# A change to a kernel

A Trainium2 kernel in Tile. Each change is traced through the code before it is run; then its result is given, and at the end why.

## The inputs

From the reference program:

~~~python
D_MODEL = 1024
BATCH = 1
SEQ = 2048
DEPTH = 1
N_MIXERS = 2
D_RNN = 1280
LRU_BLOCKS = 16
LRU_BLOCK_W = D_RNN // LRU_BLOCKS
CONV_W = 4
LRU_C = 8.0
N_HEADS = 16
N_KV_HEADS = 4
HEAD_DIM = 64
GROUP = N_HEADS // N_KV_HEADS
WINDOW = 128
ATT_BLOCK = WINDOW
Q_DIM = N_HEADS * HEAD_DIM
KV_DIM = N_KV_HEADS * HEAD_DIM
QKV_DIM = Q_DIM + 2 * KV_DIM
N_GROUPS = 4
EXPERTS_PER_GROUP = 8
N_EXPERTS = N_GROUPS * EXPERTS_PER_GROUP
TOP_K = 2
D_EXPERT = 512
MOE_BLOCK = 128
ALPHA = (2 * DEPTH) ** 0.25
BETA = (8 * DEPTH) ** -0.25
LN_EPS = 1e-5
N_REC_LAYERS = (DEPTH + N_MIXERS - 1) // N_MIXERS
N_ATT_LAYERS = DEPTH // N_MIXERS
kernel_name = 'hybrid_rglru_swa_sink_alibi_hmoe'
~~~

The reference program's inputs, by name, type and shape:

~~~text
x: float32 [1, 2048, 1024]
rec_w_in: float32 [1, 1024, 2560]
rec_conv_w: float32 [1, 4, 1280]
rec_conv_b: float32 [1, 1280]
rec_w_r: float32 [1, 16, 80, 80]
rec_b_r: float32 [1, 1280]
rec_w_i: float32 [1, 16, 80, 80]
rec_b_i: float32 [1, 1280]
rec_lambda: float32 [1, 1280]
rec_w_out: float32 [1, 1280, 1024]
att_w_qkv: float32 [0, 1024, 1536]
att_sinks: float32 [0, 16]
att_w_o: float32 [0, 1024, 1024]
moe_w_group: float32 [1, 1024, 4]
moe_b_group: float32 [1, 4]
moe_w_expert: float32 [1, 1024, 32]
moe_b_expert: float32 [1, 32]
moe_w1: float32 [1, 32, 1024, 512]
moe_w3: float32 [1, 32, 1024, 512]
moe_w2: float32 [1, 32, 512, 1024]
ln_g: float32 [1, 2, 1024]
ln_b: float32 [1, 2, 1024]
~~~

## The kernel

This version passes the check below. Parts that the changes do not touch are left out, as marked.

~~~python
from contextlib import ExitStack
import concourse.bass as bass
import concourse.tile as tile
from concourse import mybir
from concourse.masks import make_identity
F32 = mybir.dt.float32
F16 = mybir.dt.float16
I32 = mybir.dt.int32
U32 = mybir.dt.uint32
AF = mybir.ActivationFunctionType
OP = mybir.AluOpType
AX = mybir.AxisListType
PSUM = bass.MemoryType.PSUM
P = 128
S = 2048
D = 1024
KD = D // P
R = 1280
NT = R // P
TC = 512
CH = [(0, 512), (512, 512), (1024, 512), (1536, 256), (1792, 256)]
# ... lines 22 to 29 left out
NE = 32
NG = 4
EG = 8
F = 512
KF = F // P
NTOK = S // P
TE = S + P
RX = 1.0 / ALPHA
XQ = 4
LOGIT_PAD = -1e30
STATIC = 2
# ... lines 41 to 50 stand in the diff
NOV = 64
ON_POOL = range(1, 24, 3)
SPARE = (10, 11)
PASSES = ((0, 0), (0, 1), (1, 0))
def sides(j):
    lo = (P * j) // BW * BW
    hi = -(-(P * (j + 1)) // BW) * BW
    out = []
    if lo < P * j:
        out.append((j - 1, lo - P * (j - 1), P))
    if hi > P * (j + 1):
        out.append((j + 1, 0, hi - P * (j + 1)))
    return out
NSIDE = [sum(b - a for _, a, b in sides(j)) for j in range(NT)]
WIDE = [j for j in range(NT) if 3 * NSIDE[j] > P]
# ... lines 66 to 74 left out
class Buf:
    def __init__(b, tag):
        b.tag, b.left, b.taken, b.free = tag, 0, False, 0.0
class Plan:
    LAT = {"PE": 0.25, "ACT": 0.2, "DVE": 0.2, "SP": 1.0, "POOL": 1.0, "-": 0.0}
    PRE = {"SP": 0.65, "POOL": 1.6}
# ... lines 81 to 85 left out
    def __init__(s, slots):
        s.slots, s.ops, s.last, s.fence = slots, [], {}, 0.0
    def op(s, eng, us, emit, after=(), behind=(), dma=0.0, uses=(), want=1e9, table=None, kind=None, alt=None, fence=None):
        o = Plan.Op()
        o.eng, o.us, o.emit, o.dma, o.want, o.table = eng, us, emit, dma, want, table
        o.alt, o.fence = alt, fence
        o.after, o.behind, o.uses = list(after), list(behind), list(uses)
        if kind:
            if kind in s.last:
                o.behind.append(s.last[kind])
            s.last[kind] = o
        for b in o.uses:
            b.left += 1
        o.next, o.start, o.end, o.i = [], None, None, len(s.ops)
        for a in o.after + o.behind:
            a.next.append(o)
        s.ops.append(o)
        return o
    def ready(s, o, free):
        t = s.fence if o.fence == "r" else 0.0
        for a in o.behind:
            if a.start is None:
                return None
            t = max(t, a.start)
        for a in o.after:
            if a.end is None:
                return None
            t = max(t, a.end + (0.02 if a.eng == o.eng and not a.dma else s.LAT[a.eng]))
        n = {}
        for b in o.uses:
            if not b.taken:
                k = n[b.tag] = n.get(b.tag, -1) + 1
                f = free[b.tag][k] if k < len(free[b.tag]) else None
                if not isinstance(f, float):
# ... lines 120 to 122 left out
    def run(s):
        for o in reversed(s.ops):
            for n in o.next:
                w = n.want - o.us
                if o in n.after:
                    w -= s.LAT[o.eng] + (o.dma + s.PRE[o.eng] if o.dma else 0.0)
                o.want = min(o.want, w)
        wait = {e: sorted((o for o in s.ops if o.eng == e or o.alt and o.alt[0] == e), key=lambda o: (o.want, o.i)) for e in s.LAT}
        idle = dict.fromkeys(s.LAT, 0.0)
        free = {t: [0.0] * n for t, n in s.slots.items()}
        order, dma, table = [], 0.0, None
        while any(wait.values()):
            best = None
            for e in wait:
                top = None
                for o in wait[e][:80]:
# ... lines 139 to 141 left out
                    if t is None:
                        continue
                    t = max(t, idle[e])
                    if o.dma:
                        t = max(t, dma - s.AHEAD)
                    w = o.want
                    if o.table and not (table and table in o.table):
                        w += 3 * s.SWITCH
                    if top is None or (t, w) < top[:2] and not (w > top[1] + s.FAR and t + s.LONG * o.us > top[0]):
                        top = (t, w, o)
                if top and (best is None or top[0] < best[0]):
# ... lines 153 to 157 left out
            if e != o.eng:
                o.eng, o.us = o.alt
            o.start = t
            if o.table and not (table and table in o.table):
                table = o.table[0]
                t += s.SWITCH
            o.end = idle[o.eng] = t + o.us
            if o.dma:
                dma = o.end = max(dma, o.end + s.PRE[o.eng]) + o.dma
            if o.fence == "w":
                s.fence = max(s.fence, o.end + s.LAT[o.eng])
            for b in o.uses:
# ... lines 170 to 173 left out
                b.free = max(b.free, o.end + s.LAT[o.eng])
                if not b.left:
                    free[b.tag] = [b.free if x is b else x for x in free[b.tag]]
            order.append(o)
# ... lines 178 to 182 left out
def plan_setup(tc, io, k, cst):
    nc, plan = tc.nc, k.plan
# ... lines 185 to 189 left out
    k.before = t([P, P], F16, "before")
    k.earlier = t([NE, NE], F32, "earlier")
    k.ones = t([P, P], F16, "ones")
    k.rows = t([P, NTOK, 2, 4], I32, "rows")
# ... lines 194 to 199 left out
    k.pcol = t([P, 1], F32, "pcol")
# ... lines 201 to 205 left out
    k.due = t([P, NE], F32, "due")
# ... lines 207 to 214 left out
    def pool():
# ... lines 216 to 218 left out
        iota(k.iota32, [[1, NE]], 0, 0)
        iota(k.dif, [[1, P]], 0, -1)
        iota(k.pcol, [[1, 1]], 0, 1)
        iota(k.steps, [[P, NTOK]], 0, 0)
        for v, x in ((k.ones, 1.0), (k.rows, 0), (k.msum[:, 0], 0.0), (empty, 0), (empty[:, :, 1], 2 * S)):
            nc.gpsimd.memset(v, x)
        for j in range(2):
            for i in range(2):
                nc.gpsimd.iota(k.rows[:, :, j, i], pattern=[[P, NTOK]], base=0, channel_multiplier=1)
        for r in range(NE):
# ... lines 229 to 235 stand in the diff
            for g in range(P // w):
                nc.gpsimd.memset(k.part[w, n][g * w:(g + 1) * w], float(g))
    def derived():
        nc.gpsimd.tensor_copy(k.identh, k.ident)
        nc.gpsimd.tensor_scalar(k.before, k.dif, 0.0, None, op0=OP.is_gt)
        nc.gpsimd.tensor_scalar(k.earlier, k.dif[:NE, :NE], 0.0, None, op0=OP.is_lt)
        for b, i in ((k.bonus_row, k.iota32[:NE]), (k.bonus_col, k.pcol[:NE])):
            nc.gpsimd.tensor_scalar(b, i, -1.0, float(STATIC), op0=OP.mult, op1=OP.add)
            nc.gpsimd.tensor_scalar(b, b, 0.0, 2.0 * S, op0=OP.max, op1=OP.mult)
        for i, (w, n) in enumerate(kinds):
            if n < w:
                pc, sl = k.part[w, n], part[:, i, 2:3]
                for g in range(P // w):
                    rows = slice(g * w, (g + 1) * w)
                    nc.gpsimd.tensor_scalar(sl[rows], k.pcol[rows], float(g * w + n), 2.0 * S * P / w, op0=OP.is_ge,
                                            op1=OP.mult)
                nc.gpsimd.tensor_add(pc[:, 1:2], pc[:, 1:2], sl)
    def tables():
        tv = k.table.rearrange("(p a b) w -> p a (b w)", p=P, b=32)
        nc.sync.dma_start(tv, empty.rearrange("p b w -> p (b w)")[:, None, :].to_broadcast([P, tv.shape[1], P]))
    def router():
        nc.sync.dma_start(k.wrt, io["w_rt"])
        row = io["b_rt"]
        nc.sync.dma_start(k.brt, bass.AP(tensor=row.tensor, offset=row.offset, ap=[[0, P], [1, 40]]))
    a = plan.op("POOL", 12.0, pool, want=0.0)
    b = plan.op("POOL", 6.0, derived, [a], want=100.0)
    k.tables = plan.op("SP", 0.5, tables, [a], dma=4.0, want=120.0)
    k.router = plan.op("SP", 1.0, router, dma=0.5, want=110.0)
    k.set_up = [a, b]
EARLY = {"xraw": 2, "xt": 12, "wsp": 3, "xr": 1, "xc": 3, "xs": 3, "ge": 3, "nb": 2, "tg": 4, "ta": 2,
         "th": 2}
LATE = {"y": 10, "row": 4, "exs": 1, "rxT": 1, "route": 3}
CHOOSE = 2.5
PS1 = {"mm": 2, "ri": 2, "o": 2, "rt": 2}
class Recurrence:
    def __init__(s, tc, io, k, early, late, big, eps, lps):
        s.tc, s.nc, s.io, s.k, s.plan = tc, tc.nc, io, k, k.plan
# ... lines 273 to 283 left out
    def op(s, eng, us, emit, *a, late=False, big=False, kind=None, **kw):
        o = s.plan.op(eng, us, emit, *a, kind=kind or (eng, emit.__qualname__), **kw)
        if not late:
            s.early_ops.append(o)
        if big:
            s.big_ops.append(o)
        return o
    def vectors(s):
# ... lines 292 to 324 left out
        a = s.op("SP", 0.5, lambda: nc.sync.dma_start(vec, s.io["vec"]), dma=0.2)
        s.vec_ready = s.op("DVE", 0.5, scaled, [a])
        b = s.op("ACT", 0.4, exps, [a], table="e")
        b = s.op("DVE", 0.3, inverse, [b])
        s.decay_ready = s.op("POOL", 6.0, series, [b])
    def gate_weights(s):
# ... lines 331 to 335 left out
        for u0, u1 in ((0, 2), (2, 4), (4, NT)):
            sl, m = slice(u0, u1), u1 - u0
            for g, nm in ((0, "w_r"), (1, "w_i")):
                for side in (False, True):
                    raw, cell = Buf("row"), {}
# ... lines 341 to 345 left out
                    def lo(cell=cell, g=g, sl=sl, side=side, u0=u0, m=m):
                        raw = cell["raw"]
                        if not side:
                            nc.vector.scalar_tensor_tensor(wg[:, g, 1, sl], raw, WS, wg[:, g, 0, sl],
                                                           op0=OP.mult, op1=OP.subtract)
                            return
                        for i in range(m):
# ... lines 353 to 357 left out
                            nc.vector.scalar_tensor_tensor(o[p], raw[p, i], WS, wn[p, g, j],
                                                           op0=OP.mult, op1=OP.subtract)
                    a = s.op("SP", 0.5, load, dma=0.18 * m, uses=[raw])
# ... lines 361 to 364 left out
    def out_weights(s):
# ... lines 366 to 370 left out
        for j in range(NT):
            raw, cell = Buf("row"), {}
# ... lines 373 to 377 left out
            def lo(cell=cell, j=j):
                nc.vector.scalar_tensor_tensor(wo[:, 1, j], cell["raw"], WS, wo[:, 0, j], op0=OP.mult, op1=OP.subtract)
            a = s.op("SP", 0.5, load, dma=1.46, uses=[raw], late=True, kind="xrow")
# ... lines 381 to 383 left out
        def norms():
            for t, row in ((s.lng, s.io["ln_g"][0:1, :]), (s.lnb, s.io["ln_b"][0:1, :])):
                nc.sync.dma_start(t, bass.AP(tensor=row.tensor, offset=row.offset, ap=[[0, P], [1, D]]))
# ... lines 387 to 390 left out
        a = s.op("SP", 1.0, norms, dma=2.9, late=True)
        s.norm_ready = s.op("DVE", 1.2, scaled, [a], late=True)
    def load_x(s, c):
        nc = s.nc
        t0, n = CH[c]
        for d in range(KD):
            tag = "xraw" if c or d < 2 else "tg" if d < 6 else "ta"
            raw, xt, cell = Buf(tag), Buf("xt"), {}
# ... lines 399 to 410 left out
            a = s.op("SP", 0.5, load, dma=0.73 * n / TC, uses=[raw], kind="xraw")
            b = s.op("DVE" if c else "ACT", 0.4 * n / TC if c else act(n), hi, [a], uses=[raw, xt], kind="xhi")
            s.xt[c, d] = xt, [b, s.op("DVE", dve(n), lo, [b], uses=[raw, xt])]
    def load_w(s, c, j):
        nc = s.nc
        w, cell = Buf("wsp"), {}
# ... lines 417 to 422 left out
        def lo():
            t = s.tiles["w", c, j]
            nc.vector.scalar_tensor_tensor(t[:, 1], cell["raw"], WS, t[:, 0], op0=OP.mult, op1=OP.subtract)
# ... lines 426 to 430 left out
        if c:
            return w, [s.op("SP", 0.5, again, [s.kept[j]], dma=1.46, uses=[w], kind="whi")]
        raw = Buf("row")
        a = s.op("SP", 0.5, load, dma=1.46, uses=[raw], kind="wraw")
        b = s.op("ACT", act(D), hi, [a], uses=[raw, w], kind="whi")
        d = s.op("DVE", dve(D), lo, [b], uses=[raw, w])
        s.kept[j] = s.op("SP", 0.5, keep, [b, d], dma=1.46, uses=[w], kind="keep", want=s.at + 30.0)
        return w, [b, d]
    def group(s, c, q):
        n = TC // CH[c][1]
        return range(q * n, q * n + n)
    def halves(s, c, t, js):
        N = CH[c][1]
        return {j: t[..., i * N:(i + 1) * N] for i, j in enumerate(js)}
    def project(s, c, js, base, at):
        nc = s.nc
        p, us = Buf("mm"), 0.65 * CH[c][1] / TC
        for j in js:
# ... lines 449 to 451 left out
            for d0 in range(0, KD, n):
# ... lines 453 to 462 left out
                o = s.op("PE", us * n, mm, ws + [y for x in xs for y in x[1]], uses=[w, p] + [x[0] for x in xs],
                         want=at + us * d0, kind="proj")
# ... lines 465 to 467 left out
    def branch(s, c, js, at):
# ... lines 469 to 498 left out
        us = 2 * G * (0.08 + N / 787)
# ... lines 500 to 535 left out
    def gate(s, c, js, g, nb, nb_ops, at):
        nc, N = s.nc, CH[c][1]
        p, t, cell, out = Buf("ri"), Buf("tg"), {}, []
        for j, nb_op in zip(js, nb_ops):
# ... lines 540 to 557 left out
            us = (1.3 if j in WIDE else 0.87) * N / TC
# ... lines 559 to 561 left out
    def recur(s, c, js, at):
# ... lines 563 to 577 left out
        cut = lambda t: s.halves(c, t, js)
# ... lines 579 to 592 left out
        def root():
# ... lines 594 to 621 left out
        ys = [s.ys[sup, j] for j in js]
# ... lines 623 to 625 left out
    def out_tile(s, i, at):
# ... lines 627 to 629 left out
        row, st = Buf("row"), Buf("route")
# ... lines 631 to 652 left out
        def root():
# ... lines 654 to 657 left out
            nc.vector.scalar_tensor_tensor(z, z, cell["mv"][:, 0:1], s.lng, op0=OP.subtract, op1=OP.mult)
# ... lines 659 to 661 left out
            nc.vector.scalar_tensor_tensor(z, z, cell["sd"], s.lnb[:, h * 512:(h + 1) * 512], op0=OP.mult, op1=OP.add)
# ... lines 663 to 673 left out
        ys = [s.ys[c, j] for j in range(NT)]
# ... lines 675 to 693 left out
    def route(s, t, cell, x_ops, row, st, at):
# ... lines 695 to 750 left out
        def places():
# ... lines 752 to 756 left out
        def scatter(j):
            sc = nc.gpsimd.indirect_dma_start(
                out=k.table, out_offset=bass.IndirectOffsetOnAxis(ap=k.dest[:, t, j:j + 1], axis=0),
                in_=k.rows[:, t, j], in_offset=None, bounds_check=NE * TE - 1, oob_is_err=False)
            s.tc.declare_no_dep(sc.ins, group="scatter", reason="slots of different tokens differ")
            s.tc.add_to_no_dep_group("scatter", sc.ins)
        cs = []
        for h in range(2):
            p = Buf("rt")
            o = s.op("PE", 0.45, lambda h=h: transposes(h), [x_ops[h], *k.set_up], uses=[p, row, xT], want=at + 25.0,
                     kind="route", late=True)
            cs.append(s.op("ACT", 0.48, lambda h=h: copy(h), [o], uses=[p, xT], late=True, kind="rcopy"))
        before = []
        if t == FIRST:
            before = [s.room(k.chosen[-1], at + 20.0)]
        p = Buf("rt")
        o = s.op("PE", 1.64, logits, cs + [k.router], uses=[p, xT], want=at + 28.0, kind="route", late=True)
        c = s.op("DVE", CHOOSE, choose, [o, *before], uses=[p, st], late=True, kind="choose")
        k.chosen.append(c)
        m = s.op("DVE", 0.12, less, [c], uses=[st], late=True)
        e = s.op("ACT", 0.47, exps, [m], uses=[st], table="e", late=True)
        g = s.op("DVE", 0.66, gates, [e], uses=[st], late=True)
        p = Buf("rt")
        o = s.op("PE", 0.05, prefix, [c], uses=[p, st], want=at + 31.0, kind="route", late=True)
        d = s.op("DVE", 0.5, places, [o], uses=[p, st], late=True)
        for j in range(2):
            k.scattered.append(s.op("POOL", 1.05, lambda j=j: scatter(j), [d, g, k.tables], uses=[st], dma=0.1,
                                    want=at + 36.0, late=True, kind="scatter"))
    def room(s, last, at):
# ... lines 786 to 789 left out
        def fill():
            lack = s.l([1, STATIC], F32, "lack")
            nc.vector.tensor_scalar(lack, cell["n"], -1.0, float(P), op0=OP.mult, op1=OP.add)
            nc.vector.scalar_tensor_tensor(msum[:1, :STATIC], lack, 0.0, msum[:1, :STATIC], op0=OP.max, op1=OP.add)
        p = Buf("rt")
        o = s.op("PE", 0.1, count, [last], uses=[p], want=at, kind="route", late=True)
        return s.op("DVE", 0.15, fill, [o], uses=[p], late=True)
    def add(s, at):
        s.xt, s.xcs, s.ges, s.ys, s.kept, s.begun = {}, {}, {}, {}, {}, {}
# ... lines 799 to 802 left out
        for c, (t0, n) in enumerate(CH):
            f = n / TC
            s.load_x(c)
            groups = [s.group(c, q) for q in range(NT * n // TC)]
            us = [sum(2.6 if j in WIDE else 1.75 for j in js) * f for js in groups]
            for q, js in enumerate(groups):
# ... lines 809 to 812 left out
                if q:
                    s.recur(c, groups[q - 1], at)
                    at += us[q - 1]
# ... lines 816 to 819 left out
            at += us[-1]
# ... lines 821 to 824 left out
def plan_rank(s, k, at):
# ... lines 826 to 833 left out
    def rank():
        t = lambda shape, dtype, name: s.l(shape, dtype, name)
        row, col, gt, eq = t([NE, NE], F32, "rrow"), t([NE, 1], F32, "col"), t([NE, NE], F32, "gt"), t([NE, NE], F32, "eq")
# ... lines 837 to 839 left out
        nc.vector.tensor_scalar(gt, row, col, None, op0=OP.is_gt)
        nc.vector.scalar_tensor_tensor(eq, row, col, k.earlier, op0=OP.is_equal, op1=OP.mult)
        nc.vector.scalar_tensor_tensor(eq, gt, 1.0, eq, op0=OP.mult, op1=OP.add, accum_out=rk)
        nc.vector.tensor_scalar(k.R_, k.iota32[:NE], rk, None, op0=OP.is_equal)
        nc.vector.tensor_copy(k.vals[:, 0:1], k.pcol[:NE])
# ... lines 845 to 860 left out
    a, b, d = Buf("rt"), Buf("rt"), Buf("rt")
# ... lines 862 to 867 left out
class Completion:
    def __init__(s, k):
        s.k = k
        s.steps = [("DVE", 0.3, s.both), ("PE", 0.2, s.counts), ("DVE", 2.5, s.blocks), ("DVE", 1.2, s.overflow),
                   ("SP", 0.5, s.put_list), ("DVE", 1.2, s.experts), ("DVE", 1.2, s.turns), ("DVE", 2.1, s.last), ("DVE", 1.8, s.before),
                   ("DVE", 1.8, s.before2), ("PE", 0.6, s.count), ("DVE", 1.0, s.base), ("DVE", 1.4, s.place),
                   ("DVE", 1.4, s.tile), ("DVE", 1.0, s.row), ("DVE", 2.3, s.row2), ("PE", 1.0, s.token),
                   ("DVE", 1.0, s.check)]
    def take(s, sc):
        half, f = sc.bitcast(F16), 0
        def part(n, dtype=F32):
            nonlocal f
            v = sc[:, f:f + n] if dtype == F32 else half[:, 2 * f:2 * f + n]
# ... lines 881 to 884 left out
        s.B = part((NTOK + 1) * NE, F16).rearrange("p (t e) -> p t e", e=NE)
        s.ct, s.c, s.run, s.vi, s.one = part(2 * NTOK), part(NTOK), part(NE), part(2), part(NE)
        s.a, s.q, s.w = part(NTOK), part(NTOK), part(NTOK)
        s.I = part(NTOK * NTOK, F16).rearrange("p (t a) -> p t a", a=NTOK)
        f = 1536
        s.two = part(NOV * 2, F16)[:NE].rearrange("p (i n) -> p i n", i=2)
        s.over, s.nb, s.upto, s.scr, s.oh, s.ovone = (part(NE)[:NOV] for _ in range(6))
        s.ovs, s.lst = part(4)[:NOV], part(2)[:NOV].bitcast(I32)
        s.cmp = half[:NOV, :NE * NTOK].rearrange("p (e b) -> p e b", b=NTOK)
        s.pos = sc[:, :NTOK * NE].rearrange("p (t e) -> p t e", e=NE)
# ... lines 895 to 902 left out
    def blocks(s):
# ... lines 904 to 908 left out
        v.tensor_reduce(s.nb, s.cmp, axis=AX.X, op=OP.add)
        v.memset(s.ovone, 1.0)
        v.tensor_tensor_scan(s.upto, s.ovone, s.nb, 0.0, op0=OP.mult, op1=OP.add)
        v.tensor_scalar(s.scr, s.upto, s.k.pcol[:NOV], None, op0=OP.is_le)
        v.tensor_reduce(s.ovs[:, 0:1], s.scr, axis=AX.X, op=OP.add)
        v.tensor_scalar(s.oh, s.k.iota32[:NOV], s.ovs[:, 0:1], None, op0=OP.is_equal)
    def overflow(s):
        v = s.k.nc.vector
        v.tensor_sub(s.over, s.nb, s.upto)
        v.scalar_tensor_tensor(s.over, s.over, s.k.pcol[:NOV], s.ovone, op0=OP.add, op1=OP.mult)
        v.scalar_tensor_tensor(s.over, s.over, float(P), s.k.caps, op0=OP.mult, op1=OP.add)
        v.scalar_tensor_tensor(s.scr, s.over, 1.0, s.oh, op0=OP.mult, op1=OP.mult, accum_out=s.ovs[:, 1:2])
        v.scalar_tensor_tensor(s.scr, s.pb[:, 0], 1.0, s.oh, op0=OP.mult, op1=OP.mult, accum_out=s.ovs[:, 2:3])
        v.scalar_tensor_tensor(s.lst[:, 0:1], s.ovs[:, 2:3], float(TE), s.ovs[:, 1:2], op0=OP.mult, op1=OP.add)
        v.tensor_scalar(s.lst[:, 1:2], s.ovs[:, 2:3], float(NQ * P), None, op0=OP.mult)
# ... lines 924 to 933 left out
    def last(s):
        v = s.k.nc.vector
        v.tensor_reduce(s.ct, s.A, axis=AX.X, op=OP.add)
# ... lines 937 to 941 left out
    def before(s):
        v = s.k.nc.vector
        v.memset(s.B[:, 0], 0.0)
        v.memset(s.one, 1.0)
        for t in range(8):
            v.tensor_add(s.B[:, t + 1], s.B[:, t], s.C[:, t])
    def before2(s):
        for t in range(8, NTOK):
            s.k.nc.vector.tensor_add(s.B[:, t + 1], s.B[:, t], s.C[:, t])
    def count(s):
# ... lines 952 to 954 left out
        mm(s.pt[:, :NE], s.k.ones, s.B[:, NTOK], start=True, stop=True)
        mm(s.pp, s.k.before, flat(s.C), start=True, stop=False)
        mm(s.pp, s.k.ones, flat(s.B[:, :NTOK]), start=False, stop=True)
    def base(s):
        v = s.k.nc.vector
        v.tensor_tensor_scan(s.run, s.one, s.pt[:, :NE], 0.0, op0=OP.mult, op1=OP.add)
        v.tensor_sub(s.run, s.run, s.pt[:, :NE])
        v.tensor_tensor(s.pos, s.pp.rearrange("p (t e) -> p t e", e=NE),
                        s.run[:, None, :].to_broadcast([P, NTOK, NE]), op=OP.add)
    def place(s):
        s.k.nc.vector.tensor_mul(s.pos, s.pos, s.C)
        s.k.nc.vector.tensor_reduce(s.c, s.pos, axis=AX.X, op=OP.add)
    def tile(s):
        v = s.k.nc.vector
        shape = [P, NTOK, NTOK]
        v.tensor_tensor(s.I, s.c[:, :, None].to_broadcast(shape), s.k.steps[:, None, :].to_broadcast(shape), op=OP.is_ge)
        v.tensor_reduce(s.a, s.I, axis=AX.X, op=OP.add)
# ... lines 972 to 974 left out
    def row(s):
        v = s.k.nc.vector
        v.tensor_copy(s.w, s.k.rows[:, :, 0, 0])
        v.tensor_mul(s.I, s.I, s.w[:, :, None].to_broadcast([P, NTOK, NTOK]))
        v.scalar_tensor_tensor(s.q, s.a, float(-P), s.c, op0=OP.mult, op1=OP.add)
        v.tensor_scalar(s.q, s.q, s.k.pcol, None, op0=OP.subtract)
    def row2(s):
        shape = [P, NTOK, P]
        s.k.nc.vector.tensor_tensor(s.Q, s.q[:, :, None].to_broadcast(shape), s.k.dif[:, None, :].to_broadcast(shape),
                                    op=OP.is_equal)
    def token(s):
        s.pq = s.k.psum()[:, :NTOK]
        for t in range(NTOK):
            s.k.nc.tensor.matmul(s.pq, s.Q[:, t], s.I[:, t], start=(t == 0), stop=(t == NTOK - 1))
    def check(s):
        v = s.k.nc.vector
# ... lines 991 to 998 stand in the diff
        v.tensor_scalar(s.k.nover[:, 1:2], s.vi[:1, 0:1], 1.0, float(NTOK), op0=OP.min, op1=OP.mult)
        v.tensor_scalar(s.k.nover[:, 2:3], s.vi[:1, 0:1], 1.0, None, op0=OP.min)
MOE = {"idx": 24, "sidx": 22, "sxg32": 6, "sxg64": 4, "xT": 2, "hid": 2, "y01": 2,
       "hT": 2, "h": 4, "raw": RAWS, "w": RING, "reg": 6}
SMALL = {"siq": 22, "tst": 6, "tmv": 6, "tsd": 6}
NX = P + max(sum(w for _, w, _ in units(c)) for c in CAPS)
def moe(tc, io, k, base):
    nc, plan = tc.nc, k.plan
    idf = k.identh
    k.psum = lambda: k.psy.tile([P, 512], F32, name="o", bufs=PS1["o"])
    def psum_f16():
        return k.psy.tile([P, 4, P], F32, name="rt", bufs=PS1["rt"]).rearrange("p a b -> p (a b)").bitcast(F16)
    def rest(name):
        return k.rest.tile([P, KD, P], F32, name=name, bufs=LATE[name]).rearrange("p d c -> p (d c)")
# ... lines 1013 to 1031 left out
        return w
    def split_hi(w, raw, q, scale=WS):
        o = q * WQ % 2048
        nc.scalar.activation(w[:, 0, o:o + WQ], raw, AF.Copy, scale=scale)
    def split_lo(w, raw, q):
        o = q * WQ % 2048
        nc.vector.scalar_tensor_tensor(w[:, 1, o:o + WQ], raw, WS, w[:, 0, o:o + WQ], op0=OP.mult, op1=OP.subtract)
    def scatter(to, rows, y, last, group, **kw):
        sc = nc.gpsimd.indirect_dma_start(
            out=to, out_offset=bass.IndirectOffsetOnAxis(ap=rows, axis=0), in_=y, in_offset=None,
            bounds_check=last, oob_is_err=False, **kw)
        if group:
# ... lines 1044 to 1051 stand in the diff
        def index(b, at):
            src = k.table[at(b.o, b.w), :]
            b.idx = tile_([P, 4], I32, "sidx")
            nc.sync.dma_start(b.idx, bass.AP(tensor=src.tensor, offset=src.offset,
                                             ap=[[0, b.g]] + [list(x) for x in src.ap]))
        def rows(b):
            b.gq = b.idx[:, 2:3].bitcast(F32)
            b.iq = tile_([P, 2], I32, "siq")
            nc.vector.scalar_tensor_tensor(b.iq, b.idx[:, 0:2], float(b.g), k.part[b.w, b.n],
                                           op0=OP.mult, op1=OP.add)
        def fetch(b):
            t = tile_([P, b.c], F32, f"sxg{b.w}")
            gather(t.bitcast(F16), k.xhl.rearrange("t (q c) -> (t q) c", q=b.g), b.iq[:, 0:1])
# ... lines 1065 to 1084 left out
        def y(b):
            b.yg = tile_([P, b.c], F32, f"sxg{b.w}")
            nc.scalar.activation(b.yg, b.py, AF.Copy, scale=b.gq)
        def put_y(b, t):
            scatter(k.acc.rearrange("t (q c) -> (t q) c", q=b.g), b.iq[:, 1:2], b.yg, S * b.g - 1, t,
                    compute_op=OP.add)
    class Expert:
        def __init__(b, cap, slot, static=False, place_x="row"):
            b.cap, b.n, b.slot, b.xT, b.W = cap, min(cap, P), slot, None, {}
            b.units = [Unit(o, w, n) for o, w, n in units(cap)]
            b.tokens = FIRST * P if static else S
# ... lines 1096 to 1100 left out
        def index(b, at):
            b.idx = k.rest.tile([P, 4], I32, name="idx", bufs=MOE["idx"])
            nc.sync.dma_start(b.idx[:b.n], k.table[at(0, b.n), :])
            b.gq = b.idx[:, 2:3].bitcast(F32)
        def fetch(b):
            t = rest(b.place_x)
            gather(t[:b.n].bitcast(F16), k.xhl[:b.tokens], b.idx[:b.n, 0:1])
# ... lines 1108 to 1113 left out
        def put_xT(b, a):
            if b.xT is None:
# ... lines 1116 to 1141 left out
        def down(b, h):
            py = b.py[h] = k.psum()[:b.n]
            for i in range(KF):
                for m, (a, q) in enumerate(PASSES):
                    o = (i % 2) * D + h * 512
                    nc.tensor.matmul(py, k.hT[b.slot][:, a, i, :b.n], b.W["w2", i // 2][:, q, o:o + 512],
                                     start=(i == 0 and m == 0), stop=(i == KF - 1 and m == 2))
        def y(b, h):
            if h == 0:
                b.yg = rest("row")
            nc.scalar.activation(b.yg[:b.n, h * 512:(h + 1) * 512], b.py[h], AF.Copy, scale=b.gq[:b.n])
# ... lines 1153 to 1159 stand in the diff
            nc.vector.scalar_tensor_tensor(z, b.py[h], b.gq[:b.n], z, op0=OP.mult, op1=OP.add)
            if h == 0:
                b.st = tile_([P, 2, 6], F32, "tst")[:b.n]
            nc.vector.bn_stats(b.st[:, h], z)
            if h == 1:
                b.mv = tile_([P, 2], F32, "tmv")[:b.n]
                nc.vector.bn_aggr(b.mv, b.st.rearrange("p a b -> p (a b)"))
# ... lines 1167 to 1179 stand in the diff
            pairs[i // 2] = tile_([P, 2, D], F32, "y01") if i < NTOK - 2 else split_tile().rearrange(
                "p a c -> p (a c)").bitcast(F32).rearrange("p (j c) -> p j c", j=2)
        return pairs[i // 2]
    class Tail:
        def __init__(b, i):
            b.i = i
        def fetch(b):
            b.z = pair(b.i)[:, b.i % 2]
            gather(b.z, k.acc, k.tok[:, b.i:b.i + 1])
        def stats(b):
            z, st = b.z, tile_([P, 2, 6], F32, "tst")
            for n in range(2):
                nc.vector.bn_stats(st[:, n], z[:, n * 512:(n + 1) * 512])
            b.mv = tile_([P, 2], F32, "tmv")
            nc.vector.bn_aggr(b.mv, st.rearrange("p a b -> p (a b)"))
        def root(b):
            b.sd = tile_([P, 1], F32, "tsd")
            nc.scalar.activation(b.sd, b.mv[:, 1:2], AF.Sqrt, bias=k.eps2)
        def sums(b):
            b.mv, b.sd = tile_([P, 2], F32, "tmv"), tile_([P, 1], F32, "tsd")
            nc.scalar.activation(b.z, b.z, AF.Identity, accum_out=b.mv[:, 1:2])
            nc.scalar.mul(b.mv[:, 0:1], b.mv[:, 1:2], 1.0 / D)
            nc.scalar.mul(b.sd, b.mv[:, 1:2], -1.0 / D)
        def squares(b):
            nc.scalar.activation(rest("row"), b.z, AF.Square, bias=b.sd, accum_out=b.mv[:, 1:2])
            nc.scalar.activation(b.sd, b.mv[:, 1:2], AF.Sqrt, bias=k.eps2, scale=1.0 / D)
        def norm(b):
            nc.vector.scalar_tensor_tensor(b.z, b.z, b.mv[:, 0:1], k.lng2, op0=OP.subtract, op1=OP.mult)
        def shift(b):
            nc.vector.reciprocal(b.sd, b.sd)
            nc.vector.scalar_tensor_tensor(b.z, b.z, b.sd, k.lnb2, op0=OP.mult, op1=OP.add)
        def store(b):
            scatter(k.out, k.tok_out[:, b.i:b.i + 1], b.z, S - 1, "out")
    B = [Expert(CAPS[ORDER[t]], t % MOE["hT"], t < STATIC, "row" if t < STATIC else ("exs", "rxT")[t % 2]) for t in range(NE)]
# ... lines 1214 to 1220 left out
    at, now = {}, base
    for what, t, i in seq:
        b = B[t]
        cols = b.cols[i]
        at[what, t, i] = now
        if what == "up":
            now += 4 * up_us(cols) + (1.0 if cols[0] == 0 else 0.0) + 0.4 * len(b.units) * (cols[1] > P)
        else:
            now += 5.2 * (cols[0] == 0) + sum(2.0 if u.w == 32 else 2.8 for u in b.units) * (cols[1] > P)
            at["end", t + 1] = now
    rows, raws, idx, buf, weight, scatters, reg, at_row = {}, {}, {}, {}, {}, {}, {}, {}
    def add(kind, *args, **kw):
        return plan.op(*args, kind=kind, **kw)
    def plan_index(t):
        b, r = B[t], ORDER[t]
        if r < STATIC:
            rows[t] = lambda q: slice((r * NQ + q) * P, (r * NQ + q + 1) * P)
# ... lines 1238 to 1240 left out
        else:
            def value():
                ev = nc.sync.value_load(k.er[0:1, 0, r:r + 1], min_val=0, max_val=NE - 1)
                rows[t] = lambda q: bass.ds(ev * (NQ * P) + q * P, P)
                at_row[t] = lambda o, n: bass.ds(ev * TE + o, n)
            reg[t] = Buf("reg")
            regs = [reg[t]]
            reg[t].op = add("reg", "SP", 0.5, value, [k.ranked], uses=regs)
        for v in [b] + b.units:
            buf[v, "idx"] = Buf("idx" if v is b else "sidx")
        us = [b] if r < STATIC else [b] + b.units
        for v in us:
            idx[v] = add("idx", "SP", 0.6, lambda v=v: v.index(at_row[t]),
                         k.scattered[:2 * FIRST] if r < STATIC else k.scattered,
                         behind=[x.op for x in regs] + [k.big_done] * (r >= STATIC), dma=0.1,
                         uses=regs + [buf[v, "idx"]])
        if r < STATIC:
            for v in b.units:
                idx[v] = add("idxB", "SP", 0.6, lambda v=v: v.index(at_row[t]), k.scattered, behind=[k.big_done],
                             dma=0.1, uses=[buf[v, "idx"]])
    def plan_fetch(t):
        b = B[t]
        xT = buf[b, "xT"] = Buf("xT")
        for i in range(2):
            buf[b, "copies", i] = []
        for v in [b] + b.units:
            part = len(b.cols) - 1 if v is not b else 0
            copies, sfx = buf[b, "copies", part], "B" * part
            xs = Buf(b.place_x if v is b else f"sxg{v.w}")
            g = idx[v] if v is b else add("rows" + sfx, "DVE", 0.15, v.rows, [idx[v]], uses=[buf[v, "idx"]])
            f = add("fetch" + sfx, "POOL", 1.05, v.fetch, [g] + (k.x1_ready if part or t >= STATIC else k.x1_ready[:FIRST]), dma=1.46 * (b.n if v is b else v.w) / P,
                    uses=[buf[v, "idx"], xs])
            for a in range(2 if v is b else 1):
                pt = Buf("rt")
                if v is b:
                    us, m, what, put = 0.45, 8 * b.n, lambda a=a: b.transpose(a), lambda a=a: b.put_xT(a)
                else:
                    us, m, what, put = 0.057 * v.c / 64, 2 * v.c, v.transpose, lambda v=v: v.put_xT(b.xT)
                p = add("x" + sfx, "PE", us, what, [f], behind=[k.big_done], uses=[xs, pt],
                        want=at["up", t, part] - 1.5)
                copies.append(add("xT" + sfx, "ACT", act(m), put, [p], uses=[pt, xT]))
    def plan_weight(t, n, h):
        key = (t, n, h)
        spare, i = len(weight) in SPARE, len(weight)
        w, done = Buf("y01" if spare else "w"), []
        regs = [reg[t]] if reg[t] else []
        for q in range(h * 2048 // WQ, (h + 1) * 2048 // WQ):
            raw = Buf("raw")
            def load(q=q):
                raws[t, n, q] = load_raw(n, q, rows[t])
            on_pool = i * 2048 // WQ + q % (2048 // WQ) in ON_POOL
            def hi(q=q, on_pool=on_pool):
                if q * WQ % 2048 == 0:
                    B[t].W[n, h] = split_tile(spare)
                split_hi(B[t].W[n, h], raws[t, n, q], q, 1.0 if on_pool else WS)
            def lo(q=q):
                split_lo(B[t].W[n, h], raws.pop((t, n, q)), q)
            r = add("raw", "SP", 0.5, load, behind=[k.early_done] + [x.op for x in regs], dma=2.91 * WQ / 2048,
# ... lines 1299 to 1301 left out
            def rest_(q=q):
                raw, w, o = raws.pop((t, n, q)), B[t].W[n, h], q * WQ % 2048
# ... lines 1304 to 1306 left out
            a = add("w_hi", "ACT", act(WQ), hi, [r], behind=[k.big_done] * spare, uses=[raw, w])
            e, us, f = ("POOL", 2.3, rest_) if on_pool else ("DVE", dve(WQ), lo)
            done += [a, plan.op(e, us, f, [a], uses=[raw, w])]
# ... lines 1310 to 1312 left out
    def plan_up(t, i):
        b = B[t]
        cols = b.cols[i]
        if i == 0:
            buf[b, "hT"] = Buf("hT")
        hT, hids, silus, us, m = buf[b, "hT"], [Buf("hid"), Buf("hid")], [], up_us(cols), 2 * (cols[1] - cols[0])
        ready = buf[b, "h", i] = []
        for q, n in enumerate(("w1", "w3")):
            ws, ops = parts(t, n)
            for h in range(2):
                ph, hid = Buf("h"), hids[h]
                want = at["up", t, i] + (2 * q + h) * us
                o = add("up" + "B" * i, "PE", us, lambda n=n, h=h: b.up(n, h, cols), ops + buf[b, "copies", i],
                        uses=ws + [buf[b, "xT"], ph], want=want)
                soon = want + us + 1.0
                if n == "w1":
                    silus.append(add("silu" + "B" * i, "ACT", act(m), lambda h=h: b.silu(h, cols), [o], uses=[ph, hid], want=soon,
                                     table="s"))
                else:
                    x = plan.op("DVE", dve(m), lambda h=h: b.hidden(h, cols), [o, silus[h]], uses=[ph, hid], want=soon)
                    x = add("h_hi" + "B" * i, "ACT", act(m), lambda h=h: b.h_hi(h, cols), [x, started], uses=[hid, hT])
                    ready += [x, plan.op("DVE", dve(m), lambda h=h: b.h_lo(h, cols), [x], uses=[hid, hT])]
    def plan_put(t, v, yg, y, want, behind=()):
        first = v is B[t] and t < STATIC
        rows = B[t].n if v is B[t] else v.w
        return plan.op("POOL", 1.05, lambda: v.put_y(f"y{t}"), y + k.acc_ready[:FIRST if first else NTOK], behind=behind,
                       dma=1.46 * rows / P, want=want, fence="w", uses=[yg, buf[v, "idx"]])
    def plan_down(t, i):
        b = B[t]
        ws, ops = parts(t, "w2")
        want, last = at["down", t, i], len(b.cols) - 1
        scatters.setdefault(t, [])
        if i == 0:
            yg, ys, downs, pys = Buf("row"), [], [], []
            for h in range(2):
                py = Buf("o")
                o = add("down" + "B" * i, "PE", 2.6, lambda h=h: b.down(h), ops + buf[b, "h", 0], uses=ws + [buf[b, "hT"], py],
                        want=want)
# ... lines 1351 to 1364 stand in the diff
            o = add("down" + "B" * i, "PE", us, lambda u=u: u.down(b), ops + buf[b, "h", i], uses=ws + [buf[b, "hT"], py],
                    want=want)
# ... lines 1367 to 1385 stand in the diff
        pb = [Buf("o")]
        o = plan.op("DVE", 0.01, lambda: c.take(tile_([P, 2, D], F32, "y01").rearrange("p j c -> p (j c)")), [k.turned],
                    behind=[k.big_done], uses=[sc])
        for i, (e, us, f) in enumerate(c.steps):
            us_ = [sc] + (pb if f in (c.counts, c.blocks, c.overflow) else py if f in (c.count, c.base) else
# ... lines 1391 to 1404 stand in the diff
            o = plan.op(e, us, f, [o, norms], uses=[y] + [Buf("row")] * (f == b.squares), want=end + TW,
                        table="q" if e == "ACT" else None)
        add("out", "POOL", 1.05, b.store, [o], uses=[y], dma=1.46, want=end + 25.0)
        return o
    for t in range(NE):
        plan_index(t)
        plan_fetch(t)
    for what, t, i in seq:
        if i == 0:
            for n in ("w1", "w3") if what == "up" else ("w2",):
                for h in range(2):
                    plan_weight(t, n, h)
    def start():
        k.hT = [once([P, 2, KF, NX], F16, f"hT{i}") for i in range(MOE["hT"])]
        k.eps2 = once([P, 1], F32, "eps2")
        k.nlast = once([1, 3], I32, "nlast")
        k.tok, k.tok_out = once([P, NTOK], I32, "tok"), once([P, NTOK], I32, "tok_out")
        nc.gpsimd.memset(k.eps2, EPS)
        for x in k.hT:
            nc.gpsimd.memset(x, 0.0)
    def load_norms():
        for t, row in ((k.lng2, io["ln_g"][1:2, :]), (k.lnb2, io["ln_b"][1:2, :])):
            nc.sync.dma_start(t, bass.AP(tensor=row.tensor, offset=row.offset, ap=[[0, P], [1, D]]))
    started = plan.op("POOL", 3.1, start, behind=[k.big_done], want=base)
    norms = plan.op("SP", 1.0, load_norms, k.x1_ready, behind=[started, k.early_done], dma=2.9, want=base + 100.0)
    for what, t, i in seq:
# ... lines 1431 to 1441 stand in the diff
            one = once([1, 2], I32, "oone")
            nc.sync.dma_start(one, k.olist[bass.ds(i, 1), :])
            place = nc.sync.value_load(one[0:1, 0:1], min_val=0, max_val=NE * TE - P)
            row = nc.sync.value_load(one[0:1, 1:2], min_val=0, max_val=(NE - 1) * NQ * P)
            b = Expert(P, 0)
            b.index(lambda o, n: bass.ds(place + o, n))
            b.fetch()
            for a in range(2):
                b.transpose(a)
                b.put_xT(a)
            for n in ("w1", "w3", "w2"):
                for q in range(4096 // WQ):
                    raw = load_raw(n, q, lambda q: bass.ds(row + q * P, P))
# ... lines 1455 to 1469 left out
            b.put_y(None)
        with tc.For_i(0, again, 1) as i:
            t = Tail(0)
            t.z = tile_([P, 2, D], F32, "y01")[:, 0]
            nc.sync.dma_start(t.z, k.acc[bass.ds(i * P, P), :])
            for f in (t.stats, t.root, t.norm, t.shift):
                f()
            nc.sync.dma_start(k.out[bass.ds(i * P, P), :], t.z)
def program(tc, io, out):
    k = K()
    k.out, k.nc = out, tc.nc
    plan = k.plan = Plan({**EARLY, **LATE, **PS1, **MOE})
    k.x1_ready, k.acc_ready, k.chosen, k.scattered = [], [], [], []
    with ExitStack() as cx:
        dr = cx.enter_context(tc.tile_pool(name="dram", bufs=1, space=bass.MemoryType.DRAM))
        k.acc = dr.tile([S, D], F32, name="acc")
        k.xhl = dr.tile([S, 2 * D], F16, name="xhl")
        k.wpre = dr.tile([2 * NT, P, 2 * D], F16, name="wpre")
        k.table = dr.tile([NE * TE, 4], I32, name="table")
# ... lines 1489 to 1491 left out
        keep = pool(cx, "keep")
        k.rest, k.psy = pool(cx, "rest", side="right"), pool(cx, "rest_ps", side="right", space=PSUM)
        early, big = ExitStack(), ExitStack()
        rec = Recurrence(tc, io, k, pool(early, "early"), k.rest, pool(big, "big", side="right"),
                         pool(early, "early_ps", space=PSUM), k.psy)
        plan_setup(tc, io, k, keep)
        end = rec.add(8.0)
        plan_rank(rec, k, end + 40.0)
# ... lines 1500 to 1507 left out
        k.early_done = plan.op("-", 0.0, weights_pools, behind=rec.early_ops)
        k.big_done = plan.op("-", 0.0, work_pools, behind=rec.big_ops + [k.early_done])
        k.lng2, k.lnb2 = rec.lng, rec.lnb
        moe(tc, io, k, end + 20.0)
def prepare(inp):
# ... lines 1513 to 1515 left out
    vec = np.stack([inp["rec_conv_w"][0][t] for t in range(4)]
                   + [inp["rec_conv_b"][0], inp["rec_b_r"][0], inp["rec_b_i"][0], inp["rec_lambda"][0]], axis=-1)
    w_in = inp["rec_w_in"][0].reshape(KD, P, 2 * NT, P).transpose(2, 1, 0, 3)
    def gate_tiles(w):
# ... lines 1520 to 1524 left out
        for j in range(NT):
            cols = slice(j * P, (j + 1) * P)
            own[:, j] = full[cols, cols]
            rows = np.concatenate([full[i * P + a:i * P + b, cols] for i, a, b in sides(j)])
            if j not in WIDE:
                rows = np.concatenate([rows] * 3)
            side[:len(rows), j] = rows
# ... lines 1532 to 1552 left out
def kernel(**inputs):
# ... lines 1554 to 1560 left out
    out = nc.dram_tensor("out", (S, D), F32, kind="ExternalOutput").ap()
# ... lines 1562 to 1564 left out
    return np.asarray(r.results[0]["out"]).reshape(1, S, D)
~~~

## The check

Each version is built for the chip and then run in the instruction-level simulator with its race detector on. The run must end, and the outputs must be finite and agree with the reference within bounds. A version can fail by a data race, a semaphore race, a deadlock, NaN or inf, wrong values, a read of memory that it has not written, or a refusal by the build. The simulator fills memory that was never written with NaN and refuses most reads of bytes that still belong to an earlier tile. Tile gives a tile its slot at its first write; tiles of one tag take their slots in the order in which the code first writes them, while other ready work may be reordered; a deadlock over slots is found when the kernel is built.

## Change 1, to the kernel above

~~~diff
--- before.py
+++ after.py
@@ -41,10 +41,11 @@
 FIRST = 12
 CAPS = [192, 192, 224, 192, 184, 176, 168, 164, 160, 160, 156, 152, 152, 148, 148, 144, 140, 140, 136, 136,
         128, 128, 128, 126, 124, 120, 120, 120, 120, 116, 112, 112]
-ORDER = [0, 1, 17, 16, 18, 15, 19, 14, 20, 13, 21, 12, 22, 11, 2, 23, 3, 24, 4, 25, 5, 26, 6, 27, 7, 28, 8, 29, 9, 30, 10, 31]
+ORDER = [0, 1, 17, 16, 18, 15, 19, 14, 20, 13, 21, 12, 22, 11, 2, 23, 3, 24, 4, 25, 5, 26, 6, 27, 7, 28, 8, 10, 29, 9, 30, 31]
 TW = 15.0
 BY_ACT = 12
-TAIL = [13, 16, 18, 19, 21, 22, 24, 25, 26, 28, 29, 30, 31, 31, 32, 32]
+TAIL = [13, 16, 18, 19, 21, 22, 24, 25, 26, 27, 28, 29, 30, 31, 31, 31]
+DIRECT, LATE_TILES = 2, 2
 WQ = 1024
 NQ = 4096 // WQ
 RING, RAWS = 10, 6
@@ -229,7 +230,7 @@
             nc.gpsimd.memset(k.trow[:, ORDER[r]:ORDER[r] + 1], float(r))
             if r == 0 or CAPS[r] != CAPS[r - 1]:
                 nc.gpsimd.memset(k.caps[:, r:], float(CAPS[r]))
-            due = [P * sum(x <= t + 1 for x in TAIL[:-1]) for t in (r - 1, r)]
+            due = [P * sum(x <= t + 1 for x in TAIL[:-LATE_TILES]) for t in (r - 1, r)]
             if r == 0 or due[0] != due[1]:
                 nc.gpsimd.memset(k.due[:, r:], float(due[1]))
         for w, n in kinds:
@@ -991,8 +992,9 @@
         v.tensor_copy(s.k.tok, s.pq)
         v.tensor_copy(s.k.tok_out, s.pq)
         m = s.vi[:, 1:2]
-        v.tensor_scalar(m, s.k.pcol, float(S - P), s.run[:, NE - 1:NE], op0=OP.add, op1=OP.is_ge)
-        v.scalar_tensor_tensor(s.k.tok_out[:, NTOK - 1:], m, 2.0 * S, s.pq[:, NTOK - 1:], op0=OP.mult, op1=OP.add)
+        for i in range(NTOK - LATE_TILES, NTOK):
+            v.tensor_scalar(m, s.k.pcol, float(P * i), s.run[:, NE - DIRECT:NE - DIRECT + 1], op0=OP.add, op1=OP.is_ge)
+            v.scalar_tensor_tensor(s.k.tok_out[:, i:i + 1], m, 2.0 * S, s.pq[:, i:i + 1], op0=OP.mult, op1=OP.add)
         v.tensor_tensor(s.run, s.run, s.k.due, op=OP.is_lt)
         v.tensor_reduce(s.vi[:, 0:1], s.run, axis=AX.X, op=OP.add)
         v.tensor_add(s.vi[:1, 0:1], s.vi[:1, 0:1], s.k.nover[:, 0:1])
@@ -1044,8 +1046,8 @@
             tc.declare_no_dep(sc.ins, group=group, reason="slots have rows of their own")
             tc.add_to_no_dep_group(group, sc.ins)
     def gather(to, frm, rows):
-        nc.gpsimd.indirect_dma_start(out=to, out_offset=None, in_=frm,
-                                     in_offset=bass.IndirectOffsetOnAxis(ap=rows, axis=0))
+        return nc.gpsimd.indirect_dma_start(out=to, out_offset=None, in_=frm,
+                                            in_offset=bass.IndirectOffsetOnAxis(ap=rows, axis=0))
     class Unit:
         def __init__(b, o, w, n):
             b.o, b.w, b.n, b.g, b.c = o, w, n, P // w, D * w // P
@@ -1153,7 +1155,7 @@
         def put_y(b, t):
             scatter(k.acc[:b.tokens], b.idx[:b.n, 1:2], b.yg[:b.n], b.tokens - 1, t, compute_op=OP.add)
         def last_fetch(b):
-            b.z = rest("row")[:b.n]
+            b.z = b.o = rest("row")[:b.n]
             gather(b.z, k.acc, b.idx[:b.n, 0:1])
         def last_z(b, h):
             z = b.z[:, h * 512:(h + 1) * 512]
@@ -1167,13 +1169,16 @@
         def last_root(b):
             b.sd = tile_([P, 1], F32, "tsd")[:b.n]
             nc.scalar.activation(b.sd, b.mv[:, 1:2], AF.Sqrt, bias=k.eps2[:b.n])
+        def put_z(b, t):
+            scatter(k.acc, b.idx[:b.n, 1:2], b.z, S - 1, f"y{t}")
+            b.o = rest("row")[:b.n]
         def last_norm(b):
-            nc.vector.scalar_tensor_tensor(b.z, b.z, b.mv[:, 0:1], k.lng2[:b.n], op0=OP.subtract, op1=OP.mult)
+            nc.vector.scalar_tensor_tensor(b.o, b.z, b.mv[:, 0:1], k.lng2[:b.n], op0=OP.subtract, op1=OP.mult)
         def last_shift(b):
             nc.vector.reciprocal(b.sd, b.sd)
-            nc.vector.scalar_tensor_tensor(b.z, b.z, b.sd, k.lnb2[:b.n], op0=OP.mult, op1=OP.add)
+            nc.vector.scalar_tensor_tensor(b.o, b.o, b.sd, k.lnb2[:b.n], op0=OP.mult, op1=OP.add)
         def last_store(b):
-            scatter(k.out, b.idx[:b.n, 1:2], b.z, S - 1, "out")
+            scatter(k.out, b.idx[:b.n, 1:2], b.o, S - 1, None)
     pairs = {}
     def pair(i):
         if i // 2 not in pairs:
@@ -1351,14 +1356,12 @@
                 want += 2.6
                 downs.append(o)
                 pys.append(py)
-                if t < NE - 1:
+                if t < NE - DIRECT:
                     ys.append(add("y", "ACT", 0.6, lambda h=h: b.y(h), [o], uses=[py, yg, buf[b, "idx"]], want=want + 1.4))
-            if t < NE - 1:
+            if t < NE - DIRECT:
                 scatters[t].append(plan_put(t, b, yg, ys, want + 3.4))
             else:
-                zs = plan_last(downs, pys)
-                ys = [plan.op("ACT", 0.6, lambda h=h: b.y(h), [zs[h]], uses=[pys[h], yg], want=want + 12.0) for h in range(2)]
-                k.last_put = lambda after: plan_put(t, b, yg, ys, at["end", NE] + 30.0, after)
+                plan_direct(t, downs, pys, want)
         for u in b.units if i == last else ():
             py, yg = Buf("o"), Buf(f"sxg{u.w}")
             us = 2.0 if u.w == 32 else 2.8
@@ -1367,19 +1370,27 @@
             want += us
             y = plan.op("ACT", act(u.c), u.y, [o], uses=[py, yg, buf[u, "idx"]], want=want + 3.0)
             scatters[t].append(plan_put(t, u, yg, [y], want + 5.0))
-    def plan_last(downs, pys):
-        b = B[-1]
-        z, want, zs = Buf("row"), at["end", NE], []
-        o = plan.op("POOL", 1.05, b.last_fetch, [idx[b]] + [x for t in range(NE - 1) for x in scatters[t]],
-                    dma=1.46 * b.n / P, uses=[z], want=want - 5.0, fence="r")
+    def plan_direct(t, downs, pys, want):
+        b = B[t]
+        z = Buf("row")
+        o = plan.op("POOL", 1.05, b.last_fetch, [idx[b]] + [x for i in range(t) for x in scatters[i]],
+                    dma=1.46 * b.n / P, uses=[z, buf[b, "idx"]], want=want - 5.0, fence="r")
         for h in range(2):
-            o = plan.op("DVE", 1.45, lambda h=h: b.last_z(h), [o, downs[h]], uses=[z, pys[h]], want=want + h)
-            zs.append(o)
-        for e, us, f in (("ACT", 0.2, b.last_root), ("DVE", 1.2, b.last_norm), ("DVE", 1.3, b.last_shift)):
-            o = plan.op(e, us, f, [o, norms], uses=[z], want=want + 3.0, table="q" if e == "ACT" else None)
+            o = plan.op("DVE", 1.45, lambda h=h: b.last_z(h), [o, downs[h]], uses=[z, pys[h], buf[b, "idx"]], want=want + h)
+        out = z
+        if t < NE - 1:
+            out = Buf("row")
+            scatters[t].append(plan.op("POOL", 1.05, lambda: b.put_z(t), [o], dma=1.46 * b.n / P, want=want + 3.0,
+                                       fence="w", uses=[z, out, buf[b, "idx"]]))
+        root = plan.op("ACT", 0.2, b.last_root, [o], want=want + 3.0, table="q")
+        o = plan.op("DVE", 1.2, b.last_norm, [o, norms], behind=scatters[t], uses=[z, out], want=want + 3.0)
+        o = plan.op("DVE", 1.3, b.last_shift, [o, root], uses=[out], want=want + 3.0)
         k.last = o
-        plan.op("POOL", 1.05, b.last_store, [o], uses=[z], dma=1.46 * b.n / P, want=want + 5.0)
-        return zs
+        if t == NE - 1:
+            yg = Buf("row")
+            for h in range(2):
+                plan.op("ACT", 0.6, lambda h=h: b.y(h), [downs[h]], behind=[root], uses=[pys[h], yg], want=want + 30.0)
+        plan.op("POOL", 1.05, b.last_store, [o], uses=[out, buf[b, "idx"]], dma=1.46 * b.n / P, want=want + 5.0)
     def plan_completion():
         c = Completion(k)
         sc, py, pq = Buf("y01"), [Buf("o"), Buf("o")], [Buf("o")]
@@ -1391,14 +1402,13 @@
                          pq if f in (c.token, c.check) else [])
             o = plan.op(e, us, f, [o], uses=us_, want=at["end", 5] + 8.0 * i)
         return o
-    k.fetched, places = [], {}
+    places = {}
     def plan_tail(i, complete):
         b, r = Tail(i), TAIL[i]
         y = places.setdefault(i // 2, Buf("y01" if i < NTOK - 2 else "w"))
         end = at["end", min(r, NE)]
         o = add("tail", "POOL", 1.05, b.fetch, [complete] + [x for t in range(min(r - 1, NE)) for x in scatters[t]],
                 dma=1.46, uses=[y], want=end, fence="r")
-        k.fetched.append(o)
         stats = [("DVE", 1.35, b.stats), ("ACT", 0.2, b.root)] if i < BY_ACT else [
             ("ACT", 1.4, b.sums), ("ACT", 1.4, b.squares)]
         for e, us, f in (*stats, ("DVE", 1.2, b.norm), ("DVE", 1.3, b.shift)):
@@ -1431,11 +1441,11 @@
         (plan_up if what == "up" else plan_down)(t, i)
     complete = plan_completion()
     ends = [plan_tail(i, complete) for i in range(NTOK)]
-    k.last_put(k.fetched)
     plan.op("DVE", 0.1, lambda: nc.vector.tensor_copy(k.nlast, k.nover), ends + [k.last])
     with tc.manual_schedule():
         plan.run()
     with tc.For_i(0, nc.values_load(k.nlast[:, 2:3], min_val=0, max_val=1), 1):
+        B[-1].put_y(None)
         n = nc.values_load(k.nlast[:, 0:1], min_val=0, max_val=64)
         again = nc.values_load(k.nlast[:, 1:2], min_val=0, max_val=NTOK)
         with tc.For_i(0, n, 1) as i:
~~~

### Trace

1. The hunks, in order.
- `ORDER`: rank 10 (cap 156) moves to turn 27; turns 28 to 31 are ranks 29, 9, 30, 31. `TAIL` now ends 30, 31, 31, 31. New constants are `DIRECT, LATE_TILES = 2, 2`.
- `due` counts `TAIL[:-2]`; touches `k.due`.
- `check` masks `k.tok_out` columns 14 and 15 with `s.run[:, 30]`.
- `gather` returns its instruction.
- `last_fetch` sets `b.o = b.z`. New `put_z` scatters `b.z` into `k.acc` in group `f"y{t}"` and takes a new "row" tile. Norm and shift write `b.o`. `last_store` leaves group "out".
- `plan_down`: turns 30 and 31 go to `plan_direct`; touches tags "row", "o", "idx", "tst", "tmv", "tsd".
- `k.fetched` and `k.last_put` go. `B[-1].put_y(None)` moves into the conditional `For_i`.

2. Direct turns. `B[30]` has `CAPS[30]` = 112 and `B[31]` has `CAPS[31]` = 112. Both are below 128, so `b.n` = 112. `units` is left out; with `b.n` covering the whole cap, no unit rows are expected. `ORDER` still holds each of 0 to 31 once.

3. Turn 30 values. `last_fetch` waits on `scatters[0..29]` and gathers `k.acc` rows `idx[:,0]`. `last_z` forms `z = py*gq + z`. `put_z` writes `z` to rows `idx[:,1]` with no add, which equals the old `put_y` sum. Empty slots carry `2 * S` in column 1 and are dropped by `bounds_check` with `oob_is_err=False`. `last_norm` reads `b.z` and writes the fresh `b.o`, so `put_z` and `last_norm` are both readers of `z`. `behind=scatters[t]` makes `put_z` run first, so `b.o` is the new tile. At t = 31, `scatters[31]` is empty and `b.o` is `b.z`, as before.

4. Can turn 30's incomplete rows survive in `k.out`? A token of both turns 30 and 31 is stored by turn 30 without turn 31's term. Turn 31 fetches after `scatters[30]`, which holds `put_z`, and stores the full row. Both stores pass group `None`, so `if group:` skips `declare_no_dep` and the write-after-write on `k.out` is tracked in emission order. In the plan both wait in the POOL list. Store 30 needs root, norm and shift after `put_z`. Store 31 needs `put_z`'s DMA, the fetch DMA, two `last_z`, root, norm and shift, with later `want`. Store 30 is emitted first.

5. Tail indices. A token's place `s.c` is `s.run` at its last turn plus its rank, so `run[e]` counts tokens finished before turn e. Tail i fetches after `scatters[t]` for `t in range(TAIL[i]-1)`. `due[r] = P * sum(x <= r + 1)`: a tile with `TAIL` = x is counted from r = x-1, requiring `run[x-1] >= P*(i+1)`, so its tokens end at turns up to x-2, exactly the range waited on.
- Tile 0: x = 13, turns 0 to 11.
- Tile 9: x = 27, turns up to 25.
- Tile 13: x = 31, `due[30]` = 14·128 = 1792, turns up to 29.
- Tiles 14 and 15: x = 31, not in `due`. Row p is masked when `p + P*i >= run[30]`, by adding 4096, beyond `S - 1`.

When `run < due` anywhere, `vi` is nonzero and the conditional loop rewrites all 16 tiles. Otherwise every token of turns 30 and 31 has place ≥ `run[30]` ≥ 1792, lies in tile 14 or 15 and is masked. Tail stores and direct stores then address disjoint rows, and each row has a writer.

6. `put_z` against the tail fetches. Tails 13 to 15 read `k.acc` while `put_z` may write it; previously `k.last_put(k.fetched)` sat behind all fetches. Group "y30" has `put_z` as its only member, the declaration names a group, and the gathers declare nothing. Tile therefore orders read against write either way. Rows that differ between the two orders are the masked ones, and they are finite in both.

7. `B[-1].put_y(None)` in the loop reads `b.idx` and `b.yg`. Who writes `yg`? The two `b.y(h)` ops, planned before `plan.run()`; ACT `Copy` from PSUM into SBUF with a pointer scale is legal. h = 0 and h = 1 share `want + 30.0` and `downs[0]` precedes `downs[1]`, so h = 0 creates the tile first. Both columns halves are written on 112 partitions, and the scatter reads `[:b.n]`.

8. Does holding `yg` starve the "row" tag (`LATE["row"]` = 4)? In the plan, `Buf("row")` for `yg` is freed after `y(1)`; in Tile the tile lives until the loop's read. After `y(1)` the plan can hand out four more row buffers while Tile has three. Candidates at that time: `z30`, `out30`, `z31` and the one-instruction scratch of `squares` for tiles 12 to 15. `y(0)` is `behind=[root]` of turn 31, hence after `last_z` 31, after `put_z`. `z30` is released by `put_z` and `last_norm` 30, which waits on nothing later than `put_z`'s issue and DVE. If `z30`, `out30`, `z31` and `yg` were all live, a `squares` on ACT would wait for `last_norm` 30, which needs no ACT op. `out30` itself is taken in the plan at `put_z`, before `yg` exists. No cycle forms there.

9. Inside the loop. `put_y(None)` runs before the inner loops; `Expert(P, 0)` then needs row tiles for its fetch and its `yg`, two of the three that are left while `B[31]`'s `yg` stays held. The `idx` tile of `B[31]` is also held until the loop. All 32 `index` ops precede `last_store` 31 through the scatter chain, and the plan counts that buffer until then, so no later planned op wants an "idx" slot. The loop's `b.index` has 23 others. Both tiles stay live, so no other tile owns the bytes. When the trip count is 0, `k.acc` lacks turn 31 and nothing reads it again. When it is 1, `put_y` adds turn 31 once, ahead of the `again` reads, as a tracked access.

10. PSUM tag "o", two slots. Turn 30's banks are read only by `last_z` on DVE, so `downs` 31 wait for it; that chain needs nothing from turn 31. At turn 31 the DVE read in `last_z(h)` and the ACT read in `y(h)` hit one bank. The Trainium skill, "PSUM — Partial Sum Buffer", counts read against read on two engines as a collision. The old data edge `[zs[h]]` is gone, but `behind=[root]` puts `y` after `last_root` on ACT, a strict FIFO queue by that page, and `last_root` waits for `bn_aggr` at the end of `last_z(1)`. Both DVE reads are finished by then.

11. Small tags. "tst", "tmv" and "tsd" have six slots and no plan `Buf`; one more user appears at turn 30 beside up to three tails at x = 31 and turn 31, with tail 12 possibly finishing. Tails are limited by their pair buffers, and the total reaches six at most.

12. Weighing. No fault is certain. The riskiest new accesses are the loop's read of `b.yg` and `b.idx`, closed by the tiles staying live and by `behind=[root]` limiting row pressure, and the double store to `k.out`, closed by group `None`. A slot deadlock over "row" or the small tags remains possible on a schedule not computed by hand. The forecast is a pass.

Verdict before the run: it passes the check (chance of passing: 69 in 100).

### Result

The version passed the check. It also gave the right result on a Trainium2 chip.

## Why change 1 passed

A near version failed with a data race:

~~~text
RaceCondition: Single-core race (core 0)
WRITE(acc_57) without proper synchronization with prior op READ(acc_57) that updates DMASW5_49 to 336, but this WRITE only waited on DMASW5_49 >= 320. Both are SDMA packets (numbered per (queue, engine) ring, over the whole run, in the order their producers registered them): prior is packet #165 on SWDGE queue 0 (qPoolDynamic) engine 8; current is packet #168 on SWDGE queue 0 (qPoolDynamic) engine 0: different SDMA engines of one queue, and nothing but a waited semaphore orders packets across engines. Remedy: wait the earlier DMA's semaphore before issuing the later one, or keep every packet o [cut]
[cut]
~~~

From that version to this one:

~~~diff
--- before.py
+++ after.py
@@ -1046,6 +1046,4 @@
             tc.declare_no_dep(sc.ins, group=group, reason="slots have rows of their own")
             tc.add_to_no_dep_group(group, sc.ins)
-            if to is not k.out:
-                tc.declare_no_dep(sc.ins, group="tails", reason="nothing is added to a token that is complete")
     def gather(to, frm, rows):
         return nc.gpsimd.indirect_dma_start(out=to, out_offset=None, in_=frm,
@@ -1193,5 +1191,5 @@
         def fetch(b):
             b.z = pair(b.i)[:, b.i % 2]
-            tc.add_to_no_dep_group("tails", gather(b.z, k.acc, k.tok[:, b.i:b.i + 1]).ins)
+            gather(b.z, k.acc, k.tok[:, b.i:b.i + 1])
         def stats(b):
             z, st = b.z, tile_([P, 2, 6], F32, "tst")
~~~

The most fragile place is `k.acc` in DRAM. `Tail.fetch` gathers from it while scatters of later turns still write it, and the change adds a writer, `put_z`. In the plan, tails 13 to 15 list `complete` and, among the scatters, only `scatters[0..29]` as edges, and no plan edge orders `put_z` after any tail fetch.

The order comes from the code: the plain line `gather(b.z, k.acc, k.tok[:, b.i:b.i + 1])` joins no group, and `scatter` waives dependencies only against its own `group`. Tile therefore makes a later write wait for the earlier read. Either emission order gives right values, because `check` masks the rows of turns 30 and 31 in columns 14 and 15 of `tok_out`; if such a row falls in an earlier tile, `run < due` holds and the conditional loop rewrites all 16 tiles.

The near version put the gathers in group "tails" and had every grouped scatter to `k.acc` declare no dependency on it. The message shows that missing edge: a WRITE of `acc_57` waited on `DMASW5_49 >= 320`, while the prior READ raises it to 336, one DMA's 16 short. The pair is likely a tail gather (engine 8) and a later `put_y` or `put_z` (engine 0). The message and the Trainium skill, "DMA: Bandwidth & Descriptors", give the same rule: sharing a queue orders nothing across DMA engines, and only a waited completion semaphore does. Whether that version gives wrong rows on a chip: not run.

The trace in hindsight. Step 6 decided it: "the gathers declare nothing", so Tile orders reads against writes of `k.acc`. It named tails 13 to 15 and `put_z`; the same line also orders earlier tails against later `put_y` scatters.

Step 11's "six at most" does not follow from the pair buffers: two "y01" slots and one "w" pair allow 6 tails, plus 2 direct turns, so 8 for "tmv" and "tsd" (tails from `BY_ACT` = 12 on take no "tst"). That bound was a guess, as was the schedule in step 8. The build settles both: no deadlock over "row", "idx" or the small tags.

Steps 2 and 6 rested on the left-out `units`; step 5's reading of `s.run` by turn rested on left-out lines.

To carry over. When a change moves or adds indirect DMAs on a DRAM tile that other DMAs gather from, list which no-dependency group each one joins or declares against. A scatter excused from an earlier gather loses its wait on that gather's semaphore, and the shared queue does not replace it across DMA engines.
